# A change to a kernel

A Trainium2 kernel in raw Bass. Each change is traced through the code before it is run; then its result is given, and at the end why.

## The inputs

From the reference program:

~~~python
D_MODEL = 1024
BATCH = 1
SEQ = 512
DEPTH = 1
CTX_LEN = 256
GRID_W = 64
N_MIXERS = 3
CHUNK = 64
Q_BLOCK = 128
EPS = 1e-6
GDN_HEADS = 8
GDN_DK = D_MODEL // GDN_HEADS
GDN_DV = D_MODEL // GDN_HEADS
GDN_CONV = 5
GDN_IN = 2 * GDN_HEADS * GDN_DK + 2 * GDN_HEADS * GDN_DV + 4 * GDN_HEADS
MLSTM_HEADS = 8
MLSTM_DQK = D_MODEL // (2 * MLSTM_HEADS)
MLSTM_DV = D_MODEL // MLSTM_HEADS
MLSTM_IN = 2 * MLSTM_HEADS * MLSTM_DQK + 2 * MLSTM_HEADS * MLSTM_DV + 4 * MLSTM_HEADS
ATTN_HEADS = 8
ATTN_KV_HEADS = 2
ATTN_GROUP = ATTN_HEADS // ATTN_KV_HEADS
ATTN_DH = D_MODEL // ATTN_HEADS
ATTN_IN = (ATTN_HEADS + 2 * ATTN_KV_HEADS) * ATTN_DH
ROPE_THETA = 10000.0
FFN_DIM = ((8 * D_MODEL // 3 + 127) // 128) * 128
FFN_CONV = 3
F32 = jnp.float32
DEPTH_2 = 2
MEM_LEN = 256
MASK_VALUE = -1e30
TINY = 1e-30
A_HEADS = 8
A_NOPE = 64
A_ROPE = 32
A_V = 64
A_Q_RANK = 384
A_KV_RANK = 256
A_QBLOCK = 128
B_HEADS = 8
B_DK = 128
B_DV = 64
B_CHUNK = 16
C_HEADS = 8
C_KV_HEADS = 2
def setup_inputs(seed=0):
    out = dict(first_inputs(seed))
    for name, value in second_inputs(seed + 1).items():
        if name != "x":
            out[name + "_2"] = value
    return out
def setup_inputs(seed=0):
    import zlib
    import numpy as np
    out = dict(_drawn_inputs(seed))
    spreads = {}
    factors = {'c_ctx': 3.87,
     'norm1_g': 5.922,
     'norm2_g': 5.338,
     'ffn_conv_b': 8.0,
     'gdn_norm_g': 8.0,
     'a_gq_2': 8.0,
     'a_gkv_2': 8.0,
     'b_gout_2': 6.671,
     'c_sink_2': 8.0,
     'g_x_2': 8.0,
     'g_mem_2': 8.0,
     'g_ffn_2': 2.676,
     'g_final_2': 2.821}
    for name, (base, spread) in spreads.items():
        noise = np.random.default_rng([zlib.crc32(name.encode()), seed]).standard_normal(out[name].shape)
        drawn = base * np.exp(spread * noise) if base else spread * noise
        out[name] = jnp.asarray(drawn.astype(out[name].dtype))
    for name, factor in factors.items():
        out[name] = (out[name] * factor).astype(out[name].dtype)
    return out
~~~

## The kernel

This version passes the check below. Parts that the changes do not touch are left out, as marked.

~~~python
import math
import numpy as np
import concourse.mybir as mybir
F32 = mybir.dt.float32
F32R = mybir.dt.float32r
ALU = mybir.AluOpType
ACT = mybir.ActivationFunctionType
AXX = mybir.AxisListType.X
EPS = 1e-6
BL = 1024
NRAW = 4
NHI = 3
# ... lines 13 to 127 left out
class Eng:
    def __init__(self, sem):
        self.sem, self.n, self.q, self.seen = sem, 0, [], {}
    def wait(self, *toks):
        for t in toks:
# ... lines 133 to 139 left out
            if self.seen.get(key, 0) < v:
                self.seen[key] = v
                self.q.append(("w", sem, v))
# ... lines 143 to 150 left out
    def mark(self):
        for it in reversed(self.q):
            if it[0] == "i":
                if not it[2]:
                    it[2] = True
                    self.n += 1
                return (self.sem, self.n)
        return None
# ... lines 159 to 168 left out
class Slot:
    def __init__(self, ap):
        self.ap, self.free, self.held = ap, [], False
class Ring:
    def __init__(self, slots):
        self.slots, self.i = slots, 0
    def get(self):
        while True:
            s = self.slots[self.i % len(self.slots)]
            self.i += 1
            if not s.held:
                return s
    def hold(self):
        s = self.get()
        s.held = True
        return s
# ... lines 185 to 189 left out
def bcl(ap, w):
    p, n = ap.shape
    return ap.unsqueeze(2).broadcast_to([p, n, w])
class Prog:
    def __init__(self, nc, ctx, d):
        self.nc, self.ctx, self.d = nc, ctx, d
        S = lambda n: ctx.enter_context(nc.semaphore(n))
# ... lines 197 to 199 left out
        self.banks = Ring([Slot(ctx.enter_context(nc.psum_tensor(f"ps{i}", [128, 512], F32))[:, :]) for i in range(8)])
# ... lines 201 to 209 left out
        self.CON = self.sb("con", o, [128, nconst])
        o += nconst
        self.VEC = self.sb("vec", o, [128, self.nv])
# ... lines 213 to 234 left out
    def sb(self, name, off, shape, dt=F32):
        self.nsb += 1
        n = 1
        for s in shape[1:]:
            n *= s
        if hasattr(self, "END"):
            assert off + n <= self.END, (name, off, n, self.END)
        t = self.nc.alloc_sbuf_tensor_at(f"{name}_{self.nsb}", shape, dt, offset=self.base + 4 * off, align_bytes=4)
        return t[tuple(slice(None) for _ in shape)]
    def con(self, name):
        o, w = self.ccols[name]
        return self.CON[:, o:o + w]
    def vec(self, name):
        o, w = self.vcols[name]
        return self.VEC[:, o:o + w]
    def all(self):
        return [self.pe.mark(), self.act.mark(), self.dve.mark(), self.pool.mark()] + self.io
    def a(self, out, in_, func, *toks, bias=0.0, scale=1.0, acc=None):
        if acc is None:
            return self.act.do(lambda e: e.activation(out, in_, func, bias=bias, scale=scale), *toks)
        return self.act.do(lambda e: e.activation(out, in_, func, bias=bias, scale=scale, accum_out=acc), *toks)
    def tt(self, eng, out, a, b, op, *toks):
        return eng.do(lambda e: e.tensor_tensor(out, a, b, op), *toks)
    def ts(self, eng, out, a, s1, op0, *toks, s2=None, op1=None):
        if op1 is None:
            return eng.do(lambda e: e.tensor_scalar(out, a, s1, None, op0), *toks)
        return eng.do(lambda e: e.tensor_scalar(out, a, s1, s2, op0, op1), *toks)
    def stt(self, out, a, s, op0, b, op1, *toks):
        return self.dve.do(lambda e: e.scalar_tensor_tensor(out=out, in0=a, scalar=s, in1=b, op0=op0, op1=op1), *toks)
    def cp(self, eng, out, a, *toks):
        if eng is self.act:
            return self.a(out, a, ACT.Copy, *toks)
        return eng.do(lambda e: e.tensor_copy(out, a), *toks)
    def mm(self, out, lhsT, rhs, start, stop, *toks, skip=False):
        self.pe.quiet(lambda e: e.matmul(out, lhsT, rhs, start=start, stop=stop, skip_group_check=skip), *toks)
    def tr(self, out, in_, *toks):
        k = in_.shape[0]
        idn = self.con("id")[0:k, 0:k]
        self.pe.quiet(lambda e: e.transpose(out, in_, idn), *toks)
    def load(self, out, in_, *toks):
# ... lines 275 to 277 left out
        self.sp.q.append(("d", lambda e: e.dma_start(out, in_), sem))
# ... lines 279 to 284 left out
    def _issue(self, b):
        s = b % NRAW
        self.sp.wait(self.pe_done.get(b - NRAW))
        dst = self.raw[:, s, :]
        self.sp.q.append(("d", lambda e: e.dma_start(dst, self.wd[b]), self.wsem[s]))
        self.dmat[b] = (self.wsem[s], 16 * (b // NRAW + 1))
    def _split(self, b):
        hi, raw, lo = self.whi[:, b % NHI, :], self.raw[:, b % NRAW, :], self.wlo[:, b % NRAW, :]
        t = self.a(hi, raw, ACT.Copy, self.dmat[b], self.pe_done.get(b - NHI))
        t2 = self.tt(self.dve, lo, raw, hi.bitcast(F32), ALU.subtract, t, self.dmat[b])
        self.splitt[b] = [t, t2]
    def take(self, key, n):
        if self.off + n > BL:
            if self.blk < 0:
                for b in range(NRAW):
                    self._issue(b)
                self._split(0)
                self._split(1)
                self.blk = 0
            else:
                self.pe_done[self.blk] = self.pe.mark()
                self.blk += 1
                self._issue(self.blk + NRAW - 1)
                self._split(self.blk + 1)
            self.off = 0
        t = Tile()
        t.hi = self.whi[:, self.blk % NHI, self.off:self.off + n]
        t.lo = self.wlo[:, self.blk % NRAW, self.off:self.off + n]
        t.toks = self.splitt[self.blk]
        self.plan.append((self.blk, self.off, key, n))
        self.off += n
        return t
    def proj(self, keys, rhs, *toks, kt=None):
        nk = len(keys)
        for k, key in enumerate(keys):
            w = self.take(key, 128)
            for out, his, los in rhs:
                self.mm(out, w.hi, his[k], k == 0, False, w.toks, *toks, kt and kt[k])
                self.mm(out, w.hi, los[k], False, False)
                self.mm(out, w.lo, his[k], False, k == nk - 1)
        return self.pe.mark()
    def projT(self, keys, n, outs, his, los, *toks, kt=None):
        nk = len(keys)
        for k, key in enumerate(keys):
            w = self.take(key, n)
            for c, (out, first) in enumerate(outs):
                h, l = his[k][:, c * 128:(c + 1) * 128], los[k][:, c * 128:(c + 1) * 128]
                self.mm(out, h, w.hi, k == 0 and first, False, w.toks, *toks, kt and kt[k], skip=True)
                self.mm(out, l, w.hi, False, False, skip=True)
                self.mm(out, h, w.lo, False, k == nk - 1, skip=True)
        return self.pe.mark()
    def rroot(self, out, tmp, src, scale, *toks):
        n = out.shape[1]
# ... lines 338 to 350 stand in the diff
            ts = []
            for k in range(nk):
                if k % 2 == 0:
                    ts.append(P.a(sq[k], xs[k], ACT.Square, *toks))
                else:
                    ts.append(P.tt(P.dve, sq[k], xs[k], xs[k], ALU.mult, *toks))
            yield
        b = P.banks.get()
        for c in range(nt):
            for k in range(len(ts)):
                P.mm(b.ap[:, c:c + 1], sq[k][:, c * 128:(c + 1) * 128], P.con("ones")[:, 0:1], k == 0, k == len(ts) - 1,
                     ts[k], b.free)
        tp = P.pe.mark()
        sm = P.sml.get()
        r, te = P.rroot(sm.ap[:, 0:nt], sm.ap[:, 8:8 + nt], b.ap[:, 0:nt], 1.0 / D, tp, sm.free)
        b.free = [te]
        yield
        b = P.banks.get()
        for c in range(nt):
            P.mm(b.ap[:, c * 128:(c + 1) * 128], sm.ap[:, c:c + 1].broadcast_to([128, 128]), P.con("id"), True, True,
# ... lines 371 to 396 stand in the diff
        o = self.WORK if off is None else off
        self.acc = self.sb("acc", o, [128, 512])
        self.accs = Ring([Slot(self.sb("accs", o + 512 + 512 * i, [128, 512])) for i in range(2)])
        self.acct = None
        self.accb = border
    def square(self, j, t):
        P = self
# ... lines 404 to 407 left out
        t1 = P.a(s.ap, P.x[:, j, :], ACT.Square, t, s.free, P.accb)
        P.acct = P.tt(P.dve, P.acc, P.acc, s.ap, ALU.add, t1, P.acct)
        s.free = [P.acct]
    def split(self, hi, lo, src, *toks, eng=None):
        t1 = self.a(hi, src, ACT.Copy, *toks)
        t2 = self.tt(eng or self.dve, lo, src, hi.bitcast(F32), ALU.subtract, t1, *toks)
        return [t1, t2]
    def setup(self):
        P, d = self, self.d
        t = [P.load(P.CON, d["consts"]), P.load(P.VEC, d["vecs"]), P.load(P.x, d["xT"])]
        P.lvl = P.sb("lvl", P.BIAS, [128, 14, 128])
        t.append(P.load(P.lvl, d["levels"].rearrange("p (a b) -> p a b", b=128)))
        P.t0 = t
        m = P.MISC
        P.modv = P.sb("modv", m, [128, 48, 2])
        P.gain = P.sb("gain", m + 96, [128, 4, 8])
        P.svec = P.sb("svec", m + 144, [128, 8, 2])
        P.shi = P.sb("shi", m + 160, [128, 8, 2], F32R)
        P.slo = P.sb("slo", m + 176, [128, 8, 2], F32R)
        P.lb = P.sb("lb", m + 192, [128, 2, 2, 2, 8])
        P.lbt = P.sb("lbt", m + 256, [128, 6, 16])
        P.sml = Ring([Slot(P.sb("sml", m + 384 + 64 * i, [128, 64])) for i in range(8)])
# ... lines 430 to 447 stand in the diff
        P.setup()
        cc = P.VEC[:, P.vcols["c"][0]:P.vcols["c"][0] + 16].rearrange("p (v k) -> p k v", v=2)
# ... lines 450 to 459 stand in the diff
        CHI = P.sb("chi", W + 8192, [128, 8, 256], F32R)
        CLO = P.sb("clo", W + 10240, [128, 8, 256], F32R)
        CSQ = P.sb("csq", W + 8192, [128, 8, 256])
        QT = P.sb("qt", W + 12288, [128, 4, 512])
        KT = P.sb("kt", W + 14336, [128, 4, 768])
        KM = P.sb("km", W + 17408, [128, 6, 512])
        VM = P.sb("vm", W + 20480, [128, 6, 512])
        SS = P.sb("ss", W + 23552, [128, 2, 512])
        G = W + 24576
        bar = P.sb("bar", G, [128, 6, 2, 2, 8])
        beta = P.sb("beta", G + 192, [128, 6, 2, 8])
        gg = P.sb("gg", G + 288, [128, 6, 2, 8])
        tmpa = P.sb("tmpa", G + 384, [128, 6, 2, 8])
        tmpb = P.sb("tmpb", G + 480, [128, 6, 2, 8])
        ex = P.sb("ex", G + 576, [128, 3, 6, 2, 8])
        nbe = P.sb("nbe", G + 864, [128, 6, 2, 8])
        ea = P.sb("ea", G + 960, [128, 2, 8])
        U = W + 25600
        P.tmp = Ring([Slot(P.sb("tmp", U + 4096 + 512 * i, [128, 512])) for i in range(4)])
        CT = P.sb("ctxt", U, [128, 8, 256])
# ... lines 480 to 539 stand in the diff
            ac = Ring([Slot(P.sb("ac", U + 1552 + 776 * i, [128, 776])) for i in range(2)])
            sg = Ring([Slot(P.sb("sg", U + 3104 + 776 * i, [128, 776])) for i in range(2)])
            for s in zb.slots:
                s.free = [P.pool.do(lambda e, o=s.ap[:, a:a + n]: e.memset(o, 0.0), border)
                          for a, n in ((0, 2), (258, 4), (774, 2))]
            def chunk(kind, i, hg=hg, zb=zb, ac=ac, sg=sg, border=border):
                c = {"q": 0, "k": 8, "v": 16}[kind] + hg * 4 + i
                bl = P.banks.get()
                rhs = [(bl.ap, *lat)]
# ... lines 549 to 558 stand in the diff
                off, n = 260, 512
                if kind != "q":
                    t1 = P.cp(P.act, z.ap[:, 2:258], bc.ap[:, 0:256], tp)
                    bc.free = [t1]
                    off, n = 0, 772
                a, s = ac.get(), sg.get()
                wv = P.vec("gconv")[:, c * 5:c * 5 + 5]
                t = P.ts(P.dve, a.ap[:, 0:n], z.ap[:, off:off + n], wv[:, 0:1], ALU.mult, t1, a.free, border)
                for j in range(1, 5):
                    t = P.stt(a.ap[:, 0:n], z.ap[:, off + j:off + j + n], wv[:, j:j + 1], ALU.mult, a.ap[:, 0:n],
                              ALU.add, t)
                z.free = [t]
                t = P.a(s.ap[:, 0:n], a.ap[:, 0:n], ACT.Sigmoid, t, s.free, border)
                if kind == "v":
                    tv = P.tt(P.pool, a.ap[:, 0:n], a.ap[:, 0:n], s.ap[:, 0:n], ALU.mult, t)
                    s.free = [tv]
                    yield
# ... lines 576 to 579 left out
                if kind == "q":
                    dst, nt = QT[:, i, :], 4
                    tm = [P.tt(P.pool, dst, a.ap[:, 0:512], s.ap[:, 0:512], ALU.mult, t, border)]
                else:
                    dst, nt = KT[:, i, :], 6
# ... lines 585 to 587 left out
                tq = P.a(s.ap[:, 0:nt * 128], dst, ACT.Square, tm)
# ... lines 589 to 594 left out
                sm = P.sml.get()
                r, te = P.rroot(sm.ap[:, 0:nt], sm.ap[:, 8:8 + nt], b.ap[:, 0:nt], 1.0, tp, sm.free)
# ... lines 597 to 600 left out
                last = []
                for m0 in range(0, nt, 4):
# ... lines 603 to 610 left out
                    last.append(t)
                sm.free = [P.pe.mark()]
                if kind == "q":
                    return
                yield
                tr6(KM, i, lambda m: dst[:, m * 128:m * 128 + 128], [last, border])
            def tr6(dst, i, src, toks):
                for m0, mn in ((0, 4), (4, 2)):
                    b = P.banks.get()
                    for m in range(mn):
                        P.tr(b.ap[:, m * 128:m * 128 + 128], src(m0 + m), toks, b.free)
                    t = P.cp(P.act, dst[:, m0:m0 + mn, i * 128:i * 128 + 128],
                             b.ap[:, 0:mn * 128].rearrange("p (a b) -> p a b", b=128), P.pe.mark())
                    b.free = [t]
            live = []
            for kind, i in [(k, i) for k in "qkv" for i in range(4)]:
# ... lines 627 to 632 stand in the diff
        border = P.all()
        tx = None
        YHI = P.sb("yhi", W + 12288, [128, 8, 512], F32R)
        YLO = P.sb("ylo", W + 16384, [128, 8, 512], F32R)
        SQ = P.sb("osq", U, [128, 8, 512])
        T1 = Ring([Slot(P.sb("t1", U + 4096 + 512 * i, [128, 512])) for i in range(2)])
        T2 = Ring([Slot(P.sb("t2", U + 5120 + 512 * i, [128, 512])) for i in range(2)])
        T3 = Ring([Slot(P.sb("t3", U + 6144 + 512 * i, [128, 512])) for i in range(2)])
        b = P.banks.get()
        ts = [P.a(SQ[:, h, :], OT[:, h, :], ACT.Square, border) if h % 2 else
              P.tt(P.dve, SQ[:, h, :], OT[:, h, :], OT[:, h, :], ALU.mult, border) for h in ks]
        for h in ks:
            for c in range(4):
                P.mm(b.ap[:, h * 4 + c:h * 4 + c + 1], SQ[:, h, c * 128:c * 128 + 128], P.con("ones")[:, 0:1], True, True,
                     ts[h], b.free)
        sm = P.sml.get()
        r, te = P.rroot(sm.ap[:, 0:32], sm.ap[:, 32:64], b.ap[:, 0:32], 1.0 / 128, P.pe.mark(), sm.free)
        b.free = [te]
        ty = []
        done = []
# ... lines 653 to 659 stand in the diff
            tr = P.pe.mark()
            s1, s2, s3 = T1.get(), T2.get(), T3.get()
            t1 = P.a(s1.ap, bg.ap, ACT.Sigmoid, tp, s1.free, border)
            t1 = P.tt(P.dve, s1.ap, bg.ap, s1.ap, ALU.mult, t1)
            bg.free = [t1]
            t2 = P.stt(s2.ap, OT[:, h, :], P.vec("gng"), ALU.mult, br.ap, ALU.mult, tr, s2.free, border)
            br.free = [t2]
            done.append(t2)
            t3 = P.tt(P.pool, s3.ap, s1.ap, s2.ap, ALU.mult, t1, t2, s3.free, border)
            s1.free = s2.free = [t3]
            tt_ = P.split(YHI[:, h, :], YLO[:, h, :], s3.ap, t3, border, eng=P.pool)
# ... lines 671 to 678 stand in the diff
        for j in ks:
            b = P.banks.get()
            tp = P.proj([("gdn_w_out", 0, k * 128, slice(j * 128, j * 128 + 128)) for k in ks], [(b.ap, *yy)], b.free, ty)
            t = P.stt(P.x[:, j, :], b.ap, P.modv[:, 16 + j, 0:1], ALU.mult, P.x[:, j, :], ALU.add, tp, tx, P.t_mod)
            b.free = [t]
            P.square(j, t)
        border = P.all()
        tg = P.stt(P.gain[:, 2, :], P.modv[:, 32:40, 0], 1.0, ALU.add, P.vec("n2"), ALU.mult, P.t_mod)
        P.tmp = Ring([Slot(P.sb("tmp", W + 8192 + 512 * i, [128, 512])) for i in range(3)])
        FH = P.sb("fh", W, [128, 8, 512], F32R)
        FL = P.sb("fl", W + 4096, [128, 8, 512], F32R)
        kt = P.rms([P.x[:, k, :] for k in ks], 512, 1024, P.gain[:, 2, :],
                   ("split", [FH[:, k, :] for k in ks], [FL[:, k, :] for k in ks]),
                   [P.acc], border, tg, shifts=P.modv[:, 24:32, 0], pre=P.acct)
        hh = ([FH[:, k, :] for k in ks], [FL[:, k, :] for k in ks])
        th = [x for y in kt for x in y]
        GH = P.sb("gh", W + 9728, [128, 11, 512], F32R)
        GL = P.sb("gl", W + 15360, [128, 11, 512], F32R)
# ... lines 697 to 703 left out
        for half in range(2):
            tgl = []
            wfree = P.all()
            for f in range(11):
                c = half * 11 + f
                bg, bv = P.banks.get(), P.banks.get()
# ... lines 710 to 728 left out
                t2 = P.split(GH[:, f, :], GL[:, f, :], v.ap, t, wfree, eng=P.pool)
# ... lines 730 to 742 left out
    def norm_x(self, gain, pre=True):
        P, W = self, self.WORK
        border = P.all()
        xs = [P.x[:, k, :] for k in range(8)]
# ... lines 747 to 750 left out
    def gdn_scan(self, hg, U, QT, KT, KM, VM, SS, gg, beta, ex, nbe, OT, t_dec):
        P = self
        sl = [[P.sb(f"u{d}{i}", U + (d * 8 + i) * 512, [128, 512]) for i in range(8)] for d in range(2)]
        v4 = lambda ap: ap.rearrange("p (a b) -> p a b", b=128)
        H = lambda ap, h: ap[:, h * 128:h * 128 + 128]
# ... lines 756 to 759 left out
        for s in range(6):
# ... lines 761 to 764 left out
            GU, ED, EQ, PP, AT, XX, YY, PT = ([sl[d][i] for d in range(2)] for i in range(8))
            AA, VV, RR, VN, VD, BV = GU, ED, GU, PP, AT, XX
# ... lines 767 to 769 left out
            for d in range(2):
# ... lines 771 to 773 left out
                te = P.a(ED[d], b.ap, ACT.Exp, P.pe.mark(), border)
# ... lines 775 to 778 left out
                tk = P.pe.mark()
# ... lines 780 to 886 left out
    def block2(self):
        P, W = self, self.WORK
        border = P.all()
# ... lines 890 to 895 left out
        b.free = [t]
        line = P.nc.dram_tensor("bias_lines", (8, 128, 512), F32, kind="Internal").ap()
        t = P.store(line, LN.unsqueeze(1).broadcast_to([8, 128, 512]), t)
        P.io = [t]
        P.bias = P.sb("bias", P.BIAS, [128, 8, 384])
        rows = line.rearrange("h i x -> h (i x)")[:, 127:127 + 128 * 511]
        P.t_bias = P.load(P.bias, rows.rearrange("h (i x) -> i h x", x=511)[:, :, 0:384], t, border)
        bl = P.vec("blb").rearrange("p (d l h) -> p d l h", d=2, l=2)
        L = [P.lbt[:, i, :].rearrange("p (d h) -> p d h", d=2) for i in range(6)]
        b0, b1 = bl[:, :, 0, :], bl[:, :, 1, :]
        t = P.tt(P.dve, L[0], b0, b1, ALU.max)
        t1 = P.tt(P.dve, L[1], b0, L[0], ALU.subtract, t)
        t2 = P.tt(P.dve, L[2], b1, L[0], ALU.subtract, t)
        t1 = P.a(L[1], L[1], ACT.Exp, t1)
        t2 = P.a(L[2], L[2], ACT.Exp, t2)
        t = P.tt(P.dve, L[3], L[1], L[2], ALU.add, t1, t2)
        t = P.dve.do(lambda e: e.reciprocal(L[4], L[3]), t)
        t1 = P.tt(P.dve, L[1], L[1], L[4], ALU.mult, t)
        t2 = P.tt(P.dve, L[2], L[2], L[4], ALU.mult, t)
# ... lines 915 to 917 left out
        P.t_lb = [P.ts(P.dve, P.lb[:, 1, l], P.lb[:, 0, l], -1.0, ALU.mult, t, t3, s2=1.0, op1=ALU.add) for l in range(2)]
# ... lines 919 to 924 left out
    def layer(self, l):
        P, W = self, self.WORK
        ks = range(8)
        P.HH = P.sb("hh", W, [128, 8, 512], F32R)
        P.HL = P.sb("hl", W + 4096, [128, 8, 512], F32R)
        P.h = ([P.HH[:, k, :] for k in ks], [P.HL[:, k, :] for k in ks])
# ... lines 931 to 945 left out
    def norm_h(self, gain):
        P, W = self, self.WORK
        border = P.all()
        P.tmp = Ring([Slot(P.sb("tmp", W + 20480 + 512 * i, [128, 512])) for i in range(4)])
        P.kt = P.rms([P.x[:, k, :] for k in range(8)], 512, 1024, P.vec(gain), ("split", *P.h), [P.acc], border, pre=P.acct)
        P.t_h = [x for y in P.kt for x in y]
    def soft_exp(self, p, s, c, scale, sm, tok, *more, extra=None):
        P = self
        mx, ng, su = (sm[:, 8 * i + c:8 * i + c + 1] for i in range(3))
        t = P.dve.do(lambda e: e.reduce_max(mx, s, AXX), tok, *more)
        if extra is not None:
            t = P.ts(P.dve, ng, mx, extra, ALU.max, t, s2=-scale, op1=ALU.mult)
        else:
            t = P.ts(P.dve, ng, mx, -scale, ALU.mult, t)
        return P.a(p, s, ACT.Exp, t, bias=ng, scale=scale, acc=su)
    def soft_norm(self, ps, sm, te, extra=None):
        P, n = self, len(ps)
# ... lines 963 to 969 left out
    def heads(self, gs):
        old = None
        for g in list(gs) + [None]:
# ... lines 973 to 977 left out
            old = g
    def mla(self, l, Y):
        P, W = self, self.WORK
        border = P.all()
        M = W + 20480
        CQ = P.sb("cq", M, [128, 3, 512])
        CK = P.sb("ck", M + 1536, [128, 2, 512])
        QH = P.sb("cqh", M + 2560, [128, 3, 512], F32R)
        QL = P.sb("cql", M + 4096, [128, 3, 512], F32R)
        KH = P.sb("ckh", M + 5632, [128, 2, 512], F32R)
        KL = P.sb("ckl", M + 6656, [128, 2, 512], F32R)
        Q = P.sb("q", M + 7680, [128, 8, 512])
        KR = P.sb("kr", M + 11776, [128, 512])
        P.tmp = Ring([Slot(P.sb("tmp", M + 12288 + 512 * i, [128, 512])) for i in range(2)])
        KK = P.sb("kk", W + 12288, [128, 8, 512])
        V = P.sb("v", W + 16384, [128, 4, 512])
        rope = P.con("rope")
        def evac(bank, out, tp):
            t = P.cp(P.act, out, bank.ap, tp, border)
            bank.free = [t]
            return t
        tq, tk = [], []
# ... lines 1000 to 1008 stand in the diff
        tkr = P.proj([("w_in_2", l, k * 128, kc) for k in ks8], [(bkr.ap, *P.h)], bkr.free, kt=P.kt)
        def roped(out, bank, tp, *toks):
            s = P.tmp.get()
            t1 = P.tt(P.dve, s.ap[64:96, :], bank.ap[96:128, :], rope[96:128, :], ALU.mult, tp, s.free, border)
            t2 = P.tt(P.dve, out, bank.ap[64:96, :], rope[64:96, :], ALU.mult, tp, border, *toks)
            t = P.tt(P.dve, out, out, s.ap[64:96, :], ALU.add, t1, t2)
            s.free = [t]
# ... lines 1016 to 1054 stand in the diff
        def head(h):
            p = pr.get()
            sm = P.sml.get()
# ... lines 1058 to 1065 stand in the diff
            sm.free = tp
            yield
            q = tr_.get()
            tq_ = []
            for kc in range(4):
                b = P.banks.get()
                for c in range(4):
                    P.tr(b.ap[:, c * 128:c * 128 + 128], p.ap[:, c, kc * 128:kc * 128 + 128], tp, b.free)
                t = P.cp(P.act if kc % 2 else P.dve, q.ap[:, kc, :], b.ap, P.pe.mark(), q.free, after)
                b.free = [t]
                tq_.append(t)
            p.free = [P.pe.mark()]
            yield
# ... lines 1079 to 1089 left out
        P.heads(head(h) for h in range(8))
    def hgrn(self, l, Y):
        P, W = self, self.WORK
        border = P.all()
        M = W + 16384
        O = P.sb("ob", W + 12288, [128, 4, 512])
# ... lines 1096 to 1108 left out
        G4 = P.sb("hg", at[0], [128, 4, 512])
# ... lines 1110 to 1113 left out
        def values():
            vb = [P.banks.get() for _ in range(4)]
# ... lines 1116 to 1118 left out
            tv = []
# ... lines 1120 to 1140 left out
        def gates(i):
            u, b, tp = units[i], units[i].b, units[i].tp
            A, B = u.ab.ap
# ... lines 1144 to 1225 left out
        def outputs(i):
            u, (h, dd) = units[i], divmod(i, 2)
            A, B = u.ab.ap
# ... lines 1229 to 1248 left out
        tg = []
# ... lines 1250 to 1285 left out
        border = P.all()
        SQ = P.sb("hsq", M, [128, 4, 512])
# ... lines 1288 to 1295 left out
        sm = P.sml.get()
        r, te = P.rroot(sm.ap[:, 0:32], sm.ap[:, 32:64], b.ap[:, 0:32], 1.0 / 64, P.pe.mark(), sm.free)
        b.free = [te]
# ... lines 1299 to 1301 left out
        sm.free = tx
# ... lines 1303 to 1312 left out
    def window(self, l, Y):
        P, W = self, self.WORK
        border = P.all()
        M = W + 20480
        Q = P.sb("wq", M, [128, 4, 512])
        K = P.sb("wk", M + 2048, [128, 512])
        V = P.sb("wv", M + 2560, [128, 4, 128])
# ... lines 1320 to 1322 left out
        tq = []
# ... lines 1324 to 1331 left out
        tp = P.proj(P.win(l, "k", 0), [(b.ap, *P.h)], b.free, kt=P.kt)
        tk = P.cp(P.act, K, b.ap, tp, border)
        b.free = [tk]
        b = P.banks.get()
        o = WIN_COLS["v"]
        tp = P.projT([("w_in_2", l, k * 128, slice(o, o + 128)) for k in ks8], 128,
                     [(b.ap[:, c * 128:c * 128 + 128], c == 0) for c in range(4)], P.h[0], P.h[1], b.free, kt=P.kt)
        tv = P.cp(P.act, V.rearrange("p a b -> p (a b)"), b.ap, tp, border)
        b.free = [tv]
# ... lines 1341 to 1389 left out
        P.heads(head(c, e) for c in range(4) for e in range(2))
    def merge(self, l, Y):
        P, W = self, self.WORK
        border = P.all()
        M = W + 20480
# ... lines 1395 to 1423 left out
    def out(self, l, name, YH, YL, ty, nk=8, r0=0, last=True):
        P = self
# ... lines 1426 to 1435 left out
        P, W = self, self.WORK
        border = P.all()
        B = W + 8192
        Q = P.sb("xq", B, [128, 8, 512])
# ... lines 1440 to 1450 left out
        P.tmp = Ring([Slot(P.sb("tmp", R + 4096 + 512 * i, [128, 512])) for i in range(2)])
        tm = P.load(MF, P.d["memT"], border)
        tq = []
# ... lines 1454 to 1462 left out
        tn = P.all()
        tk = []
# ... lines 1465 to 1471 left out
        tv = []
# ... lines 1473 to 1516 left out
        P.heads(head(h) for h in range(4))
        P.out(l, "x_wo_2", OH, OL, ty)
    def swiglu(self, l):
        P, W = self, self.WORK
        border = P.all()
# ... lines 1522 to 1548 left out
    P = Prog(nc, ctx, d)
# ... lines 1550 to 1565 left out
    P.wd = nc.dram_tensor("weights", (nblk, 128, BL), F32, kind="ExternalInput").ap()
# ... lines 1567 to 1600 left out
~~~

## The check

Each version is built for the chip and then run in the instruction-level simulator with its race detector on. The run must end, and the outputs must be finite and agree with the reference within bounds. A version can fail by a data race, a semaphore race, a deadlock, NaN or inf, wrong values, a read of memory that it has not written, or a refusal by the build. The simulator fills memory that was never written with NaN and refuses most reads of bytes that still belong to an earlier tile.

## Change 1, to the kernel above

~~~diff
--- before.py
+++ after.py
@@ -338,13 +338,14 @@
         t = self.ts(self.dve, tmp, src, scale, ALU.mult, *toks, s2=EPS, op1=ALU.add)
         return self.tt(self.pool, out, tmp, self.con("mhalf")[:, 0:n], ALU.pow, t), t
     def rms(self, *a, **kw):
-        g = self.rms_steps(*a, **kw)
+        return self.finish(self.rms_steps(*a, **kw))
+    def finish(self, g):
         while True:
             try:
                 next(g)
             except StopIteration as e:
                 return e.value
-    def rms_steps(self, xs, T, D, gains, dst, sq, *toks, shifts=None, pre=None):
+    def rms_steps(self, xs, T, D, gains, dst, sq, *toks, shifts=None, pre=None, late=None):
         P, nk, nt = self, len(xs), T // 128
         ts = [pre]
         if pre is None:
@@ -371,26 +372,29 @@
                  r, b.free)
         tp = P.pe.mark()
         sm.free = [tp]
-        outs, last = [], None
-        for k in range(nk):
-            g = gains[:, k:k + 1]
-            if dst[0] == "f32":
-                last = P.stt(dst[1][k], xs[k], g, ALU.mult, b.ap[:, 0:T], ALU.mult, tp, *toks)
-                outs.append([last])
+        outs, last = [None] * nk, None
+        vs = {}
+        for k in range(nk + 1):
+            if k < nk:
+                g = gains[:, k:k + 1]
+                s = None if dst[0] == "f32" else P.tmp.get()
+                v = dst[1][k] if s is None else s.ap[:, 0:T]
+                last = P.stt(v, xs[k], g, ALU.mult, b.ap[:, 0:T], ALU.mult, tp, s and s.free, late, *toks)
+                vs[k] = s, v, last
+                outs[k] = [last]
+            if k == 0 or dst[0] == "f32":
                 continue
-            s = P.tmp.get()
-            v = s.ap[:, 0:T]
-            last = P.stt(v, xs[k], g, ALU.mult, b.ap[:, 0:T], ALU.mult, tp, s.free, *toks)
-            hi, lo = dst[1][k], dst[2][k]
+            s, v, tv = vs[k - 1]
+            hi, lo = dst[1][k - 1], dst[2][k - 1]
             if shifts is None:
-                t1 = P.a(hi, v, ACT.Copy, last, tp)
-                t2 = P.tt(P.pool if k % 2 else P.dve, lo, v, hi.bitcast(F32), ALU.subtract, t1, last)
+                t1 = P.a(hi, v, ACT.Copy, tv, tp)
+                t2 = P.tt(P.dve if k % 2 else P.pool, lo, v, hi.bitcast(F32), ALU.subtract, t1, tv)
             else:
-                sh = shifts[:, k:k + 1]
-                t1 = P.a(hi, v, ACT.Identity, last, tp, bias=sh)
-                t2 = P.stt(lo, v, sh, ALU.add, hi.bitcast(F32), ALU.subtract, t1, last)
+                sh = shifts[:, k - 1:k]
+                t1 = P.a(hi, v, ACT.Identity, tv, tp, bias=sh)
+                t2 = P.stt(lo, v, sh, ALU.add, hi.bitcast(F32), ALU.subtract, t1, tv)
             s.free = [t1, t2]
-            outs.append([t1, t2])
+            outs[k - 1] = [t1, t2]
         b.free = [last]
         return outs
     def squares(self, border, off=None):
@@ -430,18 +434,27 @@
         P.ps = P.sb("pst", m + 896, [128, 256])
         for e in (P.pe, P.act, P.dve, P.pool):
             e.wait(t)
-    def mod_chunk(self, j):
+    def mod_group(self, g):
         P = self
         b = P.banks.get()
         for k in range(8):
-            w = P.take(("w_mod", 0, k * 128, slice(j * 128, j * 128 + 128)), 128)
-            P.mm(b.ap[:, 0:2], w.hi, P.shi[:, k, :], k == 0, False, w.toks, b.free, P.t_s)
-            P.mm(b.ap[:, 0:2], w.hi, P.slo[:, k, :], False, False)
-            P.mm(b.ap[:, 0:2], w.lo, P.shi[:, k, :], False, k == 7)
-        t = P.ts(P.dve, P.modv[:, j, :], b.ap[:, 0:2], P.vec("b_mod")[:, j:j + 1], ALU.add, P.pe.mark())
+            w = P.take(("w_mod", 0, k * 128, slice(g * 512, g * 512 + 512)), 512)
+            P.mm(b.ap[0:2, :], P.shi[:, k, :], w.hi, k == 0, False, w.toks, b.free, P.t_s)
+            P.mm(b.ap[0:2, :], P.slo[:, k, :], w.hi, False, False)
+            P.mm(b.ap[0:2, :], P.shi[:, k, :], w.lo, False, k == 7)
+        row = P.mrow.get()
+        t = P.cp(P.act, row.ap, b.ap[0:2, :], P.pe.mark(), row.free)
+        b.free = [t]
+        yield
+        b = P.banks.get()
+        for c in range(4):
+            P.tr(b.ap[:, 2 * c:2 * c + 2], row.ap[:, c * 128:c * 128 + 128], t, b.free)
+        tp = P.pe.mark()
+        row.free = [tp]
+        t = P.tt(P.dve, P.modv[:, 4 * g:4 * g + 4, :], b.ap[:, 0:8].rearrange("p (c v) -> p c v", v=2),
+                 bcl(P.vec("b_mod")[:, 4 * g:4 * g + 4], 2), ALU.add, tp)
         b.free = [t]
         P.t_mod = t
-        return t
     def block1(self):
         P, d = self, self.d
         W = P.WORK
@@ -450,10 +463,6 @@
         t = P.a(P.svec, cc, ACT.Sigmoid)
         t = P.tt(P.dve, P.svec, P.svec, cc, ALU.mult, t)
         P.t_s = P.split(P.shi, P.slo, P.svec, t)
-        for j in range(16):
-            t = P.mod_chunk(j)
-        g1 = P.vec("n1")
-        tg = [P.stt(P.gain[:, v, :], P.modv[:, 8:16, v], 1.0, ALU.add, g1, ALU.mult, t) for v in range(2)]
         HHI = P.sb("hhi", W, [128, 8, 512], F32R)
         HLO = P.sb("hlo", W + 4096, [128, 8, 512], F32R)
         HSQ = P.sb("hsq", W, [128, 8, 512])
@@ -480,60 +489,78 @@
         OT = P.sb("ot", P.X, [128, 8, 512])
         tc = P.load(CT, d["ctxT"])
         ks = range(8)
-        P.rms([CT[:, k, :] for k in ks], 256, 1024, P.gain[:, 1, :],
-              ("split", [CHI[:, k, :] for k in ks], [CLO[:, k, :] for k in ks]), [CSQ[:, k, :] for k in ks],
-              tc, tg, shifts=P.modv[:, 0:8, 1])
-        P.rms([P.x[:, k, :] for k in ks], 512, 1024, P.gain[:, 0, :],
-              ("split", [HHI[:, k, :] for k in ks], [HLO[:, k, :] for k in ks]), [HSQ[:, k, :] for k in ks],
-              tg, shifts=P.modv[:, 0:8, 0])
+        P.mrow = Ring([Slot(P.sb("mrow", W + 12288 + 512 * i, [2, 512])) for i in range(2)])
+        tg = []
+        norms = [P.rms_steps([CT[:, k, :] for k in ks], 256, 1024, P.gain[:, 1, :],
+                             ("split", [CHI[:, k, :] for k in ks], [CLO[:, k, :] for k in ks]),
+                             [CSQ[:, k, :] for k in ks], tc, shifts=P.modv[:, 0:8, 1], late=tg),
+                 P.rms_steps([P.x[:, k, :] for k in ks], 512, 1024, P.gain[:, 0, :],
+                             ("split", [HHI[:, k, :] for k in ks], [HLO[:, k, :] for k in ks]),
+                             [HSQ[:, k, :] for k in ks], shifts=P.modv[:, 0:8, 0], late=tg)]
+        old = None
+        for j in range(4):
+            g = P.mod_group(j)
+            next(g)
+            if old is not None:
+                next(old, None)
+            if j < 2:
+                next(norms[1 - j])
+            else:
+                next(norms[3 - j])
+            old = g
+        next(old, None)
+        g1 = P.vec("n1")
+        tg += [P.stt(P.gain[:, v, :], P.modv[:, 8:16, v], 1.0, ALU.add, g1, ALU.mult, P.t_mod) for v in range(2)]
+        kl, kc = (P.finish(g) for g in norms[::-1])
         lat = ([HHI[:, k, :] for k in ks], [HLO[:, k, :] for k in ks])
         ctx = ([CHI[:, k, :] for k in ks], [CLO[:, k, :] for k in ks])
-        th = P.all()
+        th = [kl, kc]
+        kt = [kl[k] + kc[k] for k in ks]
         hi6 = lambda n, k: (CHI[:, k, n * 128:n * 128 + 128], CLO[:, k, n * 128:n * 128 + 128]) if n < 2 else (
             HHI[:, k, (n - 2) * 128:(n - 1) * 128], HLO[:, k, (n - 2) * 128:(n - 1) * 128])
-        b = P.banks.get()
-        for k in ks:
-            w = P.take(("gdn_w_in", 0, k * 128, slice(4096, 4128)), 32)
+        def steps():
+            b = P.banks.get()
+            for k in ks:
+                w = P.take(("gdn_w_in", 0, k * 128, slice(4096, 4128)), 32)
+                for n in range(6):
+                    h, l = hi6(n, k)
+                    o = b.ap[:, n * 32:n * 32 + 32]
+                    P.mm(o, h, w.hi, k == 0 and n == 0, False, w.toks, b.free, th, skip=True)
+                    P.mm(o, l, w.hi, False, False, skip=True)
+                    P.mm(o, h, w.lo, False, k == 7, skip=True)
+            t = P.cp(P.dve, bar.rearrange("p a b c d -> p (a b c d)"), b.ap[:, 0:192], P.pe.mark())
+            b.free = [t]
+            dtb = P.vec("dtb").rearrange("p (a b) -> p a b", a=2)
+            alog = P.vec("alog").rearrange("p (a b) -> p a b", a=2)
+            te = P.a(ea, alog, ACT.Exp)
+            tb, ta = [], []
             for n in range(6):
-                h, l = hi6(n, k)
-                o = b.ap[:, n * 32:n * 32 + 32]
-                P.mm(o, h, w.hi, k == 0 and n == 0, False, w.toks, b.free, th, skip=True)
-                P.mm(o, l, w.hi, False, False, skip=True)
-                P.mm(o, h, w.lo, False, k == 7, skip=True)
-        t = P.cp(P.dve, bar.rearrange("p a b c d -> p (a b c d)"), b.ap[:, 0:192], P.pe.mark())
-        b.free = [t]
-        dtb = P.vec("dtb").rearrange("p (a b) -> p a b", a=2)
-        alog = P.vec("alog").rearrange("p (a b) -> p a b", a=2)
-        te = P.a(ea, alog, ACT.Exp)
-        tb, ta = [], []
-        for n in range(6):
-            tb.append(P.a(beta[:, n], bar[:, n, :, 0, :], ACT.Sigmoid, t))
-            ta.append(P.tt(P.dve, tmpa[:, n], bar[:, n, :, 1, :], dtb, ALU.add, t))
-        fl = lambda x: x.rearrange("p a b c -> p (a b c)")
-        t1 = P.ts(P.dve, fl(tmpb), fl(tmpa), -1.0, ALU.mult, ta)
-        t1 = P.tt(P.dve, fl(tmpb), fl(tmpb), fl(tmpa), ALU.min, t1)
-        t1 = P.a(fl(tmpb), fl(tmpb), ACT.Exp, t1)
-        t1 = P.a(fl(tmpb), fl(tmpb), ACT.Ln, t1, bias=P.con("ones")[:, 0:1])
-        t1 = P.stt(fl(tmpa), fl(tmpa), 0.0, ALU.max, fl(tmpb), ALU.add, t1)
-        tg = [P.stt(gg[:, n], tmpa[:, n], -1.0, ALU.mult, ea, ALU.mult, t1, te) for n in range(6)]
-        b = P.banks.get()
-        bv = b.ap[:, 0:288].rearrange("p (k n d h) -> p k n d h", k=3, n=6, d=2)
-        for kind in range(3):
-            for n in range(6):
-                for dd in range(2):
-                    m = (("inc1", "inc0"), ("str0", "str1"), ("ones", "ones"))[kind][dd]
-                    P.mm(bv[:, kind, n, dd, :], P.con(m), gg[:, n, dd, :], True, True, tg, b.free)
-        t = P.a(ex.rearrange("p k n d h -> p (k n d h)"), b.ap[:, 0:288], ACT.Exp, P.pe.mark())
-        b.free = [t]
-        t_dec = [P.stt(fl(nbe), fl(ex[:, 0]), -1.0, ALU.mult, fl(beta), ALU.mult, t, tb), t]
+                tb.append(P.a(beta[:, n], bar[:, n, :, 0, :], ACT.Sigmoid, t))
+                ta.append(P.tt(P.dve, tmpa[:, n], bar[:, n, :, 1, :], dtb, ALU.add, t))
+            fl = lambda x: x.rearrange("p a b c -> p (a b c)")
+            t1 = P.ts(P.dve, fl(tmpb), fl(tmpa), -1.0, ALU.mult, ta)
+            t1 = P.tt(P.dve, fl(tmpb), fl(tmpb), fl(tmpa), ALU.min, t1)
+            t1 = P.a(fl(tmpb), fl(tmpb), ACT.Exp, t1)
+            t1 = P.a(fl(tmpb), fl(tmpb), ACT.Ln, t1, bias=P.con("ones")[:, 0:1])
+            t1 = P.stt(fl(tmpa), fl(tmpa), 0.0, ALU.max, fl(tmpb), ALU.add, t1)
+            tg = [P.stt(gg[:, n], tmpa[:, n], -1.0, ALU.mult, ea, ALU.mult, t1, te) for n in range(6)]
+            b = P.banks.get()
+            bv = b.ap[:, 0:288].rearrange("p (k n d h) -> p k n d h", k=3, n=6, d=2)
+            for kind in range(3):
+                for n in range(6):
+                    for dd in range(2):
+                        m = (("inc1", "inc0"), ("str0", "str1"), ("ones", "ones"))[kind][dd]
+                        P.mm(bv[:, kind, n, dd, :], P.con(m), gg[:, n, dd, :], True, True, tg, b.free)
+            t = P.a(ex.rearrange("p k n d h -> p (k n d h)"), b.ap[:, 0:288], ACT.Exp, P.pe.mark())
+            b.free = [t]
+            return [P.stt(fl(nbe), fl(ex[:, 0]), -1.0, ALU.mult, fl(beta), ALU.mult, t, tb), t]
         def wkey(col):
             return [("gdn_w_in", 0, k * 128, slice(col, col + 128)) for k in ks]
-        mod_next = [16]
-        def one_mod():
-            if mod_next[0] < 48:
-                P.mod_chunk(mod_next[0])
-                mod_next[0] += 1
-        ready = th
+        P.mrow = Ring([Slot(P.sb("mrow", U + 5432 + 512 * i, [2, 512])) for i in range(2)])
+        def mods():
+            for j in range(4, 12):
+                yield from P.mod_group(j)
+        mod_steps = mods()
         for hg in range(2):
             border = P.all()
             zb = Ring([Slot(P.sb("zb", U + 776 * i, [128, 776])) for i in range(2)])
@@ -549,10 +576,10 @@
                 if kind != "q":
                     bc = P.banks.get()
                     rhs.append((bc.ap[:, 0:256], *ctx))
-                    tp = P.proj(wkey(c * 128), rhs, bl.free, bc.free, ready)
+                    tp = P.proj(wkey(c * 128), rhs, bl.free, bc.free, kt=kt)
                 else:
-                    tp = P.proj(wkey(c * 128), rhs, bl.free, ready)
-                one_mod()
+                    tp = P.proj(wkey(c * 128), rhs, bl.free, kt=kl)
+                next(mod_steps, None)
                 z = zb.get()
                 t1 = P.cp(P.act, z.ap[:, 262:774], bl.ap, tp, z.free)
                 bl.free = [t1]
@@ -627,6 +654,8 @@
                 g = chunk(kind, i)
                 next(g)
                 live = [x for x in live if next(x, 0) is None] + [g]
+                if (hg, kind, i) == (0, "q", 3):
+                    t_dec = steps()
             while live:
                 live = [x for x in live if next(x, 0) is None]
             self.gdn_scan(hg, U, QT, KT, KM, VM, SS, gg, beta, ex, nbe, OT, t_dec)
@@ -653,7 +682,6 @@
         for h in ks:
             bg, br = P.banks.get(), P.banks.get()
             tp = P.proj(wkey(3072 + h * 128), [(bg.ap, *lat)], bg.free)
-            one_mod()
             for c in range(4):
                 P.mm(br.ap[:, c * 128:c * 128 + 128], sm.ap[:, h * 4 + c:h * 4 + c + 1].broadcast_to([128, 128]),
                      P.con("id"), True, True, r, br.free)
@@ -671,8 +699,6 @@
             s3.free = tt_
             ty += tt_
         sm.free = [P.pe.mark()]
-        while mod_next[0] < 48:
-            one_mod()
         tx = P.load(P.x, d["xT"], done, ts)
         yy = ([YHI[:, k, :] for k in ks], [YLO[:, k, :] for k in ks])
         P.squares(P.pe.mark())
@@ -1000,9 +1026,17 @@
         for i in range(3):
             b = P.banks.get()
             tq.append(evac(b, CQ[:, i, :], P.proj(P.win(l, "cq", i), [(b.ap, *P.h)], b.free, kt=P.kt)))
+        sq = [Q[:, i, :] for i in range(8)]
+        nq = P.rms_steps([CQ[:, i, :] for i in range(3)], 512, 384, P.vec(f"gq{l}"),
+                         ("split", [QH[:, i, :] for i in range(3)], [QL[:, i, :] for i in range(3)]), sq[0:3], tq, border)
+        next(nq)
         for i in range(2):
             b = P.banks.get()
             tk.append(evac(b, CK[:, i, :], P.proj(P.win(l, "ckv", i), [(b.ap, *P.h)], b.free, kt=P.kt)))
+        nk = P.rms_steps([CK[:, i, :] for i in range(2)], 512, 256, P.vec(f"gkv{l}"),
+                         ("split", [KH[:, i, :] for i in range(2)], [KL[:, i, :] for i in range(2)]), sq[3:5], tk, border)
+        next(nk)
+        next(nq)
         o = WIN_COLS["kr"]
         kc = np.concatenate([np.arange(32), np.arange(32), np.arange(32), np.arange(16, 32), np.arange(16)]) + o
         bkr = P.banks.get()
@@ -1016,39 +1050,36 @@
             return t
         trk = roped(KR[64:96, :], bkr, tkr)
         bkr.free = [trk]
-        sq = [Q[:, i, :] for i in range(8)]
-        P.rms([CQ[:, i, :] for i in range(3)], 512, 384, P.vec(f"gq{l}"),
-              ("split", [QH[:, i, :] for i in range(3)], [QL[:, i, :] for i in range(3)]), sq[0:3], tq, border)
-        P.rms([CK[:, i, :] for i in range(2)], 512, 256, P.vec(f"gkv{l}"),
-              ("split", [KH[:, i, :] for i in range(2)], [KL[:, i, :] for i in range(2)]), sq[3:5], tk, border)
-        tn = P.all()
+        next(nk)
+        tkv, tqq = (P.finish(g) for g in (nk, nq))
+        tn = P.pe.mark()
         tK = [None] * 8
         trr = P.cp(P.dve, KK[64:96, :, :], bc4(KR[64:96, :], 8), trk, border)
         for c in range(4):
             b = P.banks.get()
             cols = np.concatenate([(2 * c + e) * 128 + np.arange(64) for e in range(2)])
             tp = P.proj([("a_wukv_2", l, k * 128, cols) for k in range(2)],
-                        [(b.ap, [KH[:, k, :] for k in range(2)], [KL[:, k, :] for k in range(2)])], b.free, tn)
+                        [(b.ap, [KH[:, k, :] for k in range(2)], [KL[:, k, :] for k in range(2)])], b.free, kt=tkv)
             t = [P.cp(P.act, KK[0:64, 2 * c + e, :], b.ap[64 * e:64 * e + 64, :], tp, border) for e in range(2)]
             b.free = t
             tK[2 * c], tK[2 * c + 1] = ([t[e], trr] for e in range(2))
         vb = [P.banks.get() for _ in range(4)]
         cols = np.concatenate([h * 128 + 64 + np.arange(64) for h in range(8)])
         tp = P.projT([("a_wukv_2", l, k * 128, cols) for k in range(2)], 512, [(b.ap, True) for b in vb],
-                     [KH[:, k, :] for k in range(2)], [KL[:, k, :] for k in range(2)], tn, [b.free for b in vb])
+                     [KH[:, k, :] for k in range(2)], [KL[:, k, :] for k in range(2)], [b.free for b in vb], kt=tkv)
         tv = [evac(b, V[:, c, :], tp) for c, b in enumerate(vb)]
         tQ = []
         for h in range(8):
             b = P.banks.get()
             cols = h * 96 + np.concatenate([np.arange(96), 64 + np.arange(16, 32), 64 + np.arange(16)])
             tp = P.proj([("a_wuq_2", l, k * 128, cols) for k in range(3)],
-                        [(b.ap, [QH[:, k, :] for k in range(3)], [QL[:, k, :] for k in range(3)])], b.free, tn)
+                        [(b.ap, [QH[:, k, :] for k in range(3)], [QL[:, k, :] for k in range(3)])], b.free, kt=tqq)
             t2 = roped(Q[64:96, h, :], b, tp, tn)
             t1 = P.cp(P.act, Q[0:64, h, :], b.ap[0:64, :], tp, t2, tn)
             b.free = [t1, t2]
             tQ.append([t1, t2])
         scale = 96.0 ** -0.5
-        after = P.all()
+        after = P.pe.mark()
         pr = Ring([Slot(P.sb("p", M + 2048 * i, [128, 4, 512])) for i in range(2)])
         tr_ = Ring([Slot(P.sb("ptt", M + 4096, [128, 4, 512]))])
         ob = [None]
@@ -1058,8 +1089,8 @@
             te = []
             for c in range(4):
                 b = P.banks.get()
-                P.mm(b.ap, Q[0:96, h, c * 128:c * 128 + 128], KK[0:96, h, :], True, True, tQ[h], tK[h], b.free, after)
-                te.append(P.soft_exp(p.ap[:, c, :], b.ap, c, scale, sm.ap, P.pe.mark(), p.free, sm.free))
+                P.mm(b.ap, Q[0:96, h, c * 128:c * 128 + 128], KK[0:96, h, :], True, True, tQ[h], tK[h], b.free)
+                te.append(P.soft_exp(p.ap[:, c, :], b.ap, c, scale, sm.ap, P.pe.mark(), p.free, sm.free, after))
                 b.free = [te[c]]
             yield
             tp = P.soft_norm([p.ap[:, c, :] for c in range(4)], sm.ap, te)
~~~

### Trace

1. The diff, hunk by hunk.
 - `rms` now calls `finish`. `rms_steps` gains `late`, and its last loop runs `nk + 1` trips, one step behind (`P.tmp`, `outs`).
 - `mod_chunk` becomes the generator `mod_group`: a [2,512] PSUM row, copied to `P.mrow`, transposed, added into four columns of `modv`.
 - `block1`: four groups interleave with two norms. `th` and `kt` replace `P.all()`. The gate code becomes `steps()`. A second `mrow` sits at `U + 5432`. `mods()` replaces `one_mod`.
 - `chunk` uses `kt=kt`/`kt=kl` and `next(mod_steps, None)`. `t_dec = steps()` runs after q3. The trailing mod loops go.
 - `mla`: the norms become interleaved generators. `tn` and `after` shrink from `P.all()` to `P.pe.mark()`.

2. The pipelined loop, with the two-slot ring of `mla`. Trip 0 takes slot 0 and stops at `continue`. Trip 1 takes slot 1, then splits k=0 and sets slot 0's `s.free = [t1, t2]`. Trip 2 takes slot 0 with those tokens. On trip `nk` only the split of `nk - 1` runs. Odd k means k-1 even, so `P.dve if k % 2 else P.pool` keeps the old assignment. `sh = shifts[:, k - 1:k]` is the right column. With `"f32"`, trip `nk` only continues. `b.free = [last]` names the last DVE read of the bank.

3. Is `late=tg` empty when used? The generators hold the list object, `tg += [...]` extends it in place, and the stretch reading `late` runs only in `P.finish`, after that line. The gain reads thus wait for the two `stt` writes, which wait for `P.t_mod`. The `tg` inside `steps` is local. The shift read by ScalarE waits `tv`, a DVE token behind all four groups' adds.

4. Shapes in `mod_group`. lhsT is `P.shi[:, k, :]`, [128,2]; rhs is [128,512]; the output [2,512] fp32 is 2048 bytes, exactly one bank, which the Trainium skill gives as the limit for one matmul. The transpose takes [2,128] with a 2×2 identity and writes [128,2]; four fill columns 0 to 7. The add has one PSUM input, shape [128,4,2], against `bcl` of [128,4]. Columns 4g+c and index v agree with `modv`. Four transposes each clear the bank's bits, but nothing accumulates there and data is not cleared.

5. Weights: 512 columns times 8 takes is 4096, four blocks per group. Groups 0 to 3 use blocks 0 to 15 exactly. `take` is generic in `n`, and `plan` records the new keys; the host packing lines are left out.

6. Generator counts. j=0 squares x, j=1 squares the context, j=2 and j=3 run their sums and `rroot`, then both finish. `norms[::-1]` gives `kl` from x and `kc` from the context. HSQ shares bytes with HHI: the hi writes wait `tp`, a PE mark after the sums that read HSQ. The same holds for CSQ and CHI.

7. Banks across yields: `mod_group` sets `b.free` before each yield, and `rms_steps` sets `b.free = [te]` before its second. In `chunk`, `bl` and `bc` are unfreed while `next(mod_steps, None)` takes at most two more. Four of eight means no wrap onto an unfreed bank. Only two `sml` slots of eight are held by the two norms.

8. First `mrow` at W+12288 shares bytes with QT. The QT product carries `border`, and `P.all()` there follows group 3's transposes.

9. Second `mrow`: rows U+5432..5944 and U+5944..6456. `P.tmp` slots 2 and 3 are U+5120..5632 and U+5632..6144, so row 0 overlaps slot 3, used by the context norm at k=7. The copy waits only `P.pe.mark(), row.free`, and the first q projection waits `kl`, not `kc`. Can ScalarE overwrite slot 3 while DVE's last `stt` still reads it?
 q0 fills block 16 with eight takes of 128. Its first take calls `_split(17)`, emitted after both norms. Group 4 begins with block 17, and its matmuls wait `w.toks`, which holds the DVE subtract of that split. That subtract stands behind the context norm's `t2` on DVE, which the Trainium skill describes as strict FIFO, and its count cannot be reached without the earlier marked `t2`. The ScalarE copy then waits those matmuls. ScalarE's own reads precede, in its queue, its copy in that split, whose token `w.toks` holds too, so that wait on the matmuls covers them. The overlap is ordered, through PE.

10. Later users of that area: zb, ac and sg end at U+4656. Nine `next` calls finish groups 4 to 11, and hg=0 has twelve chunks, so all are done before `gdn_scan`, whose slots cover the rows; its printed `ED` write carries a `border`, whose definition is left out. `P.t_mod` is the last group's add before `gdn_w_out` reads `modv`.

11. `steps()` runs after q3 and its matmuls wait `th`, both norms. Its buffers sit at G to G+976, above SS and below U. `t_dec` exists before the scan and persists for hg=1. K and V projections wait `kl[k] + kc[k]`; later G projections follow them on PE. `kt` is rebound only after all chunks.

12. `mla`, `tn`: Q's first five planes served as `sq`. Their readers are PE sums, which waited for the square writers, so a PE mark covers them. KH, KL, QH, QL are read under `kt=tkv` and `kt=tqq`, each holding `t1` and `t2`. `CQ` reads by DVE precede `t1`.

13. `mla`, `after`: p slots cover M..M+4096 and `ptt` M+4096..6144, over CQ, CK, QH, QL and part of KH. PE's last query matmul follows its waits on `tkv` and `tqq`, hence all DVE, GpSimd and ScalarE work on those buffers. `after` now enters `soft_exp` through `*more`: `reduce_max` waits it, and the ScalarE Exp waits `t`. The score matmul lost `after` but has `tQ[h]`, `tK[h]`. V was evacuated by ScalarE ahead of the `t1` in `tQ`, so PE is behind it as well. The output writes of `head` are left out.

14. Deadlock: every token passed names an instruction already emitted, and the CT load is queued before the first weight issue. No engine waits on something behind itself.

15. Weighing: no printed access is left unordered, and no operand is illegal. The riskiest is the `mrow` copy over `P.tmp` slot 3, closed by `w.toks` of block 17 in `P.mm(b.ap[0:2, :], P.shi[:, k, :], w.hi, ...)`. The expected result is a pass; what remains open is in left-out lines such as the tail of `head`.

Verdict before the run: it passes the check (chance of passing: 83 in 100).

### Result

The version passed the check.

## Why change 1 passed

A near version failed with a data race:

~~~text
RaceCondition: Single-core race (core 0)
WRITE(mrow_51_99) without proper synchronization with prior op READ(u13_70_118) which is Pool instruction #119, but this WRITE is only synchronized with Pool instructions through #118.
Prior Instruction I-6152 :  PL TensorTensor wait:S[s_act]>=212 out=[dt.float32@u14_71_119_set:[[512, 128], [1, 512]]] in=[dt.float32@u13_70_118_set:[[512, 128], [1, 512]], dt.float32@ex_40_88_set+136:[[288, 128], [1, 4], [0, 128]]] op=AluOpType.mult  update:S[s_pool]++1
[cut]
~~~

From that version to this one (the hunks that bear on the fault; 4 others are left out):

~~~diff
--- before.py
+++ after.py
@@ -557,7 +561,5 @@
             for j in range(4, 12):
                 yield from P.mod_group(j)
-                yield
         mod_steps = mods()
-        ready = th
         for hg in range(2):
             border = P.all()
~~~

The fragile place is the second `P.mrow` ring at `U + 5432`: rows at U+5432..5944 and U+5944..6456. `gdn_scan` later uses the same bytes: `u13` starts at U + (8+3)*512, so it spans U+5632..6144 and overlaps both rows. The copy `P.cp(P.act, row.ap, b.ap[0:2, :], P.pe.mark(), row.free)` waits only on PE and the row's last transposes, with no `border`, so it must be over before the scan.

In `mods()`, `yield from P.mod_group(j)` stands alone. Each group yields once, so one `next` ends a group and starts the next: nine calls finish groups 4 to 11, within the twelve chunks of hg=0.

The near version had a further `yield`, two calls per group. Twelve calls finished only groups 4 to 9. Call thirteen, in the first chunk of hg=1, started group 10 and wrote a row after the first scan. The message says so: the WRITE of `mrow_51_99` follows the READ of `u13_70_118` by Pool instruction #119, with synchronization only through #118. That the write is group 10's is likely. The rule, that an unlisted reader on another engine must be waited for, comes from the message and the code.

On a chip. No chip run of this version is shown, and a pass in the simulator leaves that open.

The trace in hindsight. The forecast was right. Step 10 decided it: "Nine `next` calls finish groups 4 to 11, and hg=0 has twelve chunks" recounts correctly, and the scan's slots do cover both rows. The final weighing put the `P.tmp` slot 3 overlap of step 9 first; its chain through block 17's `w.toks` holds, but the near run broke at the place step 10 closed. Step 10 leaned on the scan's `border`, whose definition is left out, and step 13 left the tail of `head` open; the pass settles both for the checker. The host packing of the new weight keys, left open in step 5, is settled too.

To carry over. When a generator that writes scratch shared with a later phase is stepped from a loop, count its yields against the loop's trips, because one extra yield can push its last writes past the phase that reuses those bytes.
